# A change to a kernel

A Trainium2 kernel in Tile for eight cores. Each change is traced through the code before it is run; then its result is given, and at the end why.

## The inputs

From the reference program:

~~~python
D_MODEL = 1024
BATCH = 1
SEQ = 512
DEPTH = 1
RET_HEADS = 8
RET_DK = 64
RET_DV = 128
DN_HEADS = 8
DN_DK = 128
DN_DV = 128
CHUNK = 128
SHORT_CONV = 4
FFN_CONV = 3
D_FF = 2816
ROPE_BASE = 10000.0
EPS = 1e-6
GN_EPS = 1e-5
RET_QK = RET_HEADS * RET_DK
RET_V = RET_HEADS * RET_DV
DN_QK = DN_HEADS * DN_DK
DN_V = DN_HEADS * DN_DV
SPLITS = (RET_QK, RET_QK, RET_V, RET_V, DN_QK, DN_QK, DN_V, DN_V, DN_HEADS, DN_HEADS, D_MODEL, D_MODEL)
D_IN = sum(SPLITS)
DN_CONV_CH = 2 * DN_QK + DN_V
kernel_name = "retention_gated_deltanet_convffn_hybrid"
_drawn_inputs = setup_float32
def setup_float32(seed: int = 0) -> dict:
    key = jax.random.key(0)
    ks = jax.random.split(key, 20)
    f32 = jnp.float32
    nrm = lambda k, shape, s: jax.random.normal(k, shape, f32) * s
    dt = jnp.exp(jax.random.uniform(ks[6], (DEPTH, DN_HEADS), f32, np.log(1e-3), np.log(1e-1)))
    return {
        "x": jax.random.normal(ks[0], (BATCH, SEQ, D_MODEL), f32),
        "g_mix": 1.0 + nrm(ks[1], (DEPTH, D_MODEL), 0.05),
        "w_in": nrm(ks[2], (DEPTH, D_MODEL, D_IN), D_MODEL ** -0.5),
        "ret_norm_g": 1.0 + nrm(ks[3], (DEPTH, RET_V), 0.05),
        "dn_conv_w": nrm(ks[4], (DEPTH, SHORT_CONV, DN_CONV_CH), SHORT_CONV ** -0.5),
        "dn_a_log": jnp.log(jax.random.uniform(ks[5], (DEPTH, DN_HEADS), f32, 1.0, 16.0)),
        "dn_dt_bias": dt + jnp.log(-jnp.expm1(-dt)),
        "dn_norm_g": 1.0 + nrm(ks[7], (DEPTH, DN_DV), 0.05),
        "w_ret_br": nrm(ks[8], (DEPTH, RET_V, D_MODEL), RET_V ** -0.5),
        "w_dn_br": nrm(ks[9], (DEPTH, DN_V, D_MODEL), DN_V ** -0.5),
        "w_o": nrm(ks[10], (DEPTH, D_MODEL, D_MODEL), D_MODEL ** -0.5),
        "g_ffn": 1.0 + nrm(ks[11], (DEPTH, D_MODEL), 0.05),
        "w_up": nrm(ks[12], (DEPTH, D_MODEL, 2 * D_FF), D_MODEL ** -0.5),
        "ffn_conv_w": nrm(ks[13], (DEPTH, FFN_CONV, 2 * D_FF), FFN_CONV ** -0.5),
        "ffn_conv_b": nrm(ks[14], (DEPTH, 2 * D_FF), 0.01),
        "w_down": nrm(ks[15], (DEPTH, D_FF, D_MODEL), D_FF ** -0.5),
        "g_final": 1.0 + nrm(ks[16], (D_MODEL,), 0.05),
    }
def setup_float32(seed=0):
    import zlib
    import numpy as np
    out = dict(_drawn_inputs(seed))
    spreads = {}
    factors = {'ret_norm_g': 3.634, 'dn_norm_g': 3.374, 'ffn_conv_b': 8.0}
    for name, (base, spread) in spreads.items():
        noise = np.random.default_rng([zlib.crc32(name.encode()), seed]).standard_normal(out[name].shape)
        drawn = base * np.exp(spread * noise) if base else spread * noise
        out[name] = __import__('jax').numpy.asarray(drawn.astype(out[name].dtype))
    for name, factor in factors.items():
        out[name] = (out[name] * factor).astype(out[name].dtype)
    return out
def setup_inputs():
    return {k: jnp.asarray(v).astype(jnp.bfloat16) for k, v in setup_float32(0).items()}
~~~

## The kernel

This version passes the check below. Parts that the changes do not touch are left out, as marked.

~~~python
import numpy as np
import ml_dtypes
import concourse.bass as bass
from concourse import mybir
BF = mybir.dt.bfloat16
F32 = mybir.dt.float32
ACTF = mybir.ActivationFunctionType
ALU = mybir.AluOpType
NPB = ml_dtypes.bfloat16
T = 512
D = 1024
C = 128
NCH = 4
EPS = 1e-6
GN_EPS = 1e-5
# ... lines 16 to 20 left out
    return {"w_down": (None, ("core_a", "core_b", "hbm"), None)}
def _consts():
    i = np.arange(128)
    ident = np.eye(128)
    fold = (i[:, None] % 64 == i[None, :] % 64).astype(np.float64)
    tri = (i[None, :] >= i[:, None]).astype(np.float64)
    tri_after = (i[None, :] < i[:, None]).astype(np.float64)
    up_incl = np.where(i[None, :] >= i[:, None], 0.0, -1e30)
    up_strict = np.where(i[None, :] > i[:, None], 0.0, -1e30)
    lo_strict_pos = -up_strict.T
    def blk(s):
        return i // s
    bd = (blk(16)[:, None] == blk(16)[None, :]).astype(np.float64)
    offs = []
    for s in (16, 32, 64):
        same = blk(2 * s)[:, None] == blk(2 * s)[None, :]
        offs.append((same & (blk(s)[:, None] < blk(s)[None, :])).astype(np.float64))
    cb = np.concatenate([ident, np.ones((128, 128)), tri, tri_after, up_incl, up_strict, lo_strict_pos, bd, *offs, fold], axis=1)
    return cb.astype(np.float32).astype(NPB)
def _head_tables():
    i = np.arange(128, dtype=np.float64)
    t = np.arange(T, dtype=np.float64)
    inv = 10000.0 ** (-np.arange(0, 64, 2, dtype=np.float64) / 64)
    ang = t[None, :] * inv[:, None]
    cos = np.concatenate([np.cos(ang), np.cos(ang)], axis=0)
    sin = np.concatenate([-np.sin(ang), np.sin(ang)], axis=0)
    rot = np.concatenate([cos, sin], axis=0)
    tabs = []
    for h in range(8):
        lg = np.log(1.0 - 2.0 ** (-5.0 - h))
        xi = np.exp(lg * (t % 128 + 1.0))
        rotq = rot * xi[None, :]
        rotk = rot * 64.0 ** -0.5
        dm = np.where(i[None, :] >= i[:, None], np.exp(-lg * (i[:, None] + 1.0)), 0.0)
        zeta = np.exp(lg * (127.0 - i))[:, None]
        cd = np.full((128, 1), np.exp(lg * 128))
        tabs.append(np.concatenate([rotq, rotk, dm, zeta, cd], axis=1))
    return np.stack(tabs).reshape(8 * 128, -1).astype(np.float32)
HT_W = 512 * 2 + 128 + 2
def kernel(tc, ins, outs):
    nc = tc.nc
    V, S, P, PE, SY = nc.vector, nc.scalar, nc.gpsimd, nc.tensor, nc.sync
    pid = SY.partition_id()
    pid_g = P.partition_id()
    x = ins["x"][0]
    w_in = ins["w_in"][0]
    cb_d = nc.inline_tensor(_consts(), name="cbt")
    ht_d = nc.inline_tensor(_head_tables(), name="htt")
    out = outs[0][0]
    with tc.sbuf_pool(name="sb", bufs=1) as sb, tc.psum_pool(name="ps", bufs=5) as psp, tc.psum_pool(name="psf", bufs=3) as psf, tc.manual_schedule(engines={mybir.EngineType.Activation}):
        def ps(name, shape=(128, 512), dt=F32):
            return psp.tile(list(shape), dt, name=name, tag="ps")
        def pf_(name, shape=(128, 512), dt=F32):
            return psf.tile(list(shape), dt, name=name, tag="psf")
        def t_(name, shape, dt=BF, tag=None):
            return sb.tile(list(shape), dt, name=name, tag=tag or name)
        xs = t_("xs", [128, 4, D])
        wt = {}
        for n in ("dk", "dq", "dv", "rq", "rk", "rv", "rg", "dz", "gr", "gd"):
            wt[n] = t_("w_" + n, [128, 8, 128])
# ... lines 81 to 87 stand in the diff
        xo = t_("xo", [64, D])
        w_ret = t_("w_ret", [128, 8, D])
        w_dn = t_("w_dn", [128, 8, D])
        w_o = t_("w_o", [128, 8, D])
        w_up = t_("w_up", [128, 8, 2 * FFC])
        w_dw = t_("w_dw", [128, 3, D])
# ... lines 94 to 110 stand in the diff
        P.dma_start(out=rowB[1:2, :], in_=ins["dn_norm_g"][0:1, :])
        P.dma_start(out=rowB[2:10, :], in_=ins["g_ffn"][0].rearrange("(k p) -> k p", p=128))
        P.dma_start(out=rowB[10:18, :], in_=ins["g_final"].rearrange("(k p) -> k p", p=128))
        SY.dma_start(out=wt["rq"][:, :, 0:64], in_=win(0, 64))
        SY.dma_start(out=wt["rk"][:, :, 0:64], in_=win(512, 64))
        SY.dma_start(out=ht[:], in_=ht_d[bass.ds(pid * 128, 128), :])
        SY.dma_start(out=wt["rv"][:], in_=win(1024, 128))
        SY.dma_start(out=wt["rg"][:], in_=win(2048, 128))
        SY.dma_start(out=wt["dz"][:], in_=win(6144, 128))
        SY.dma_start(out=wt["gr"][:], in_=win(7184, 128))
        SY.dma_start(out=wt["gd"][:], in_=win(8208, 128))
        SY.dma_start(out=xo[:], in_=x[bass.ds(pid * 64, 64), :])
        SY.dma_start(out=w_ret[:], in_=ins["w_ret_br"][0].rearrange("(k p) c -> p k c", p=128))
        SY.dma_start(out=w_dn[:], in_=ins["w_dn_br"][0].rearrange("(k p) c -> p k c", p=128))
        SY.dma_start(out=w_o[:], in_=ins["w_o"][0].rearrange("(k p) c -> p k c", p=128))
        for hf in range(2):
            SY.dma_start(out=w_up[:, :, hf * FFC:(hf + 1) * FFC],
                         in_=ins["w_up"][0][:, bass.ds(pid * FFC + hf * FF, FFC)].rearrange("(k p) c -> p k c", p=128))
            P.dma_start(out=frows[3 * hf:3 * hf + 3, :], in_=ins["ffn_conv_w"][0][:, bass.ds(pid_g * FFC + hf * FF, FFC)])
            P.dma_start(out=frows[6 + hf:7 + hf, :], in_=ins["ffn_conv_b"][0:1, bass.ds(pid_g * FFC + hf * FF, FFC)])
        wdn_src = ins["w_down"][0]
        SY.dma_start(out=w_dw[:, 0:2, :], in_=wdn_src[0:256, :].rearrange("(k p) c -> p k c", p=128))
        SY.dma_start(out=w_dw[0:96, 2, :], in_=wdn_src[256:352, :])
        ident, onesb, tri, tri_after, mUi, mUs, mLs, mBD, mO0, mO1, mO2, fold = (cb[:, 128 * n:128 * n + 128] for n in range(12))
        mOff = [mO0, mO1, mO2]
        epst = {}
        for e in (EPS, EPS * 128.0, GN_EPS):
            epst[e] = t_(f"eps{len(epst)}", [128, 1], F32)
            P.memset(epst[e][:], e)
        def rsq(dst, src, tmp, scale, eps):
            S.activation(tmp, src, ACTF.Ln, scale=scale, bias=epst[eps][0:tmp.shape[0]])
            S.activation(dst, tmp, ACTF.Exp, scale=-0.5)
        def load_lnexp():
            S.preload_act_table_set("natural_log_exp_and_others")
        def load_silu():
            S.preload_act_table_set("silu_and_others")
        def b4(m):
            return m.unsqueeze(1).broadcast_to([128, 4, 128])
        def c4(tl):
            return tl.rearrange("p (c i) -> p c i", c=4)
        s_g = t_("s_g", [128, 8, 2, 64])
        r_g = t_("r_g", [128, 8, 2, 64])
        s_r = t_("s_r", [128, 8, 64])
        r_r = t_("r_r", [128, 8, 64])
        s_d = t_("s_d", [128, 8, 64])
        r_d = t_("r_d", [128, 8, 64])
        def a2a(cc, dst, src, k):
# ... lines 158 to 196 stand in the diff
                    PE.matmul(p[:], w(k), uT[:, k, :], start=(k == 0), stop=(k == 7))
                return p
            pzz = pf_("pzz", [128, 2, 4])
            for c in range(4):
                for k in range(8):
                    PE.matmul(pzz[:, :, c], uT[:, k, c * 128:(c + 1) * 128], wba[:, k, :], start=(k == 0), stop=(k == 7))
            nea = t_("nea", [128, 1], F32)
            S.activation(nea[:], sc2[:, 0:1], ACTF.Exp)
            zc = t_("zc", [128, 2, 4], F32)
            dtb = t_("dtb", [128, 1], F32)
            V.tensor_copy(dtb[:], sc2[:, 1:2])
            V.tensor_scalar(zc[:, 0, :], pzz[:, 0, :], dtb[:], None, ALU.add)
            V.tensor_copy(zc[:, 1, :], pzz[:, 1, :])
            za = t_("zabs", [128, 2, 4], F32)
            S.activation(za[:], zc[:], ACTF.Abs)
            S.activation(za[:], za[:], ACTF.Exp, scale=-1.0)
            S.activation(za[:], za[:], ACTF.Ln, bias=1.0)
            gl = t_("gl", [128, 2, 4], F32)
            V.scalar_tensor_tensor(gl[:, 0, :], zc[:, 0, :], 0.0, za[:, 0, :], ALU.max, ALU.add)
            V.tensor_scalar(gl[:, 0, :], gl[:, 0, :], nea[:], -1.0, ALU.mult, ALU.mult)
            V.scalar_tensor_tensor(gl[:, 1, :], zc[:, 1, :], 0.0, za[:, 1, :], ALU.min, ALU.subtract)
            hl = t_("hl", [128, 2, 2, 4])
            nhl = t_("nhl", [128, 2, 2, 4])
            V.tensor_copy(hl[:, 0], gl[:])
            V.tensor_tensor(hl[:, 1], gl[:], hl[:, 0], ALU.subtract)
            V.tensor_scalar(nhl[:], hl[:], -1.0, None, ALU.mult)
            xp = {}
            def conv_in(j, n):
                p = projT(lambda k: wt[n][:, k, :], "pj")
                xp[n] = t_("xp_" + n, [128, 3 + T])
# ... lines 227 to 232 stand in the diff
                src = (nhl if neg else hl)[:, s, w, :].unsqueeze(2).broadcast_to([128, 4, 128])
                PE.matmul(c4(p[:]), lhs, src, **kw)
            def decay(name, mask, row_b, col_neg, col_b, scale):
                p = pf_("p" + name)
                PE.matmul(c4(p[:]), ident, b4(mask), start=True, stop=False)
                for s in range(2):
                    colc(p, s, 0, col_neg, tri, start=False, stop=False)
                    if col_b:
                        colc(p, s, 1, True, ident, start=False, stop=False)
                for c in range(4):
                    for s in range(2):
                        if row_b:
                            rowc(p, s, 1, c, ident, start=False, stop=False)
                        rowc(p, s, 0, c, tri, start=False, stop=(s == 1 and c == 3))
# ... lines 247 to 252 stand in the diff
            for s in range(2):
                PE.matmul(pc[:, 1, :], tri, hl[:, s, 0, :], start=(s == 0), stop=False)
                PE.matmul(pc[:, 1, :], ident, hl[:, s, 1, :], start=False, stop=(s == 1))
            for s in range(2):
                PE.matmul(pc[:, 2, :], ident, hl[:, s, 1, :], start=(s == 0), stop=(s == 1))
            for s in range(2):
# ... lines 259 to 298 stand in the diff
                    PE.transpose(p[:, c, :], src[:, c * 128:(c + 1) * 128], ident)
                return p
            def bc(col):
                return col.unsqueeze(2).broadcast_to([128, 4, 128])
            def cs(c):
                return slice(c * 128, (c + 1) * 128)
            R = {}
            def f_swap():
                for n in ("rq", "rk"):
                    P.tensor_copy(wt[n][:, :, 64:96], wt[n][:, :, 32:64])
                    P.tensor_copy(wt[n][:, :, 96:128], wt[n][:, :, 0:32])
            def f_rq():
                p = projT(lambda k: wt["rq"][:, k, :], "prq", pf_)
                R["tq"] = t_("tq", [128, T])
                V.tensor_tensor(R["tq"][:], p[:], ht[:, 0:512], ALU.mult)
            def f_rk():
                p = projT(lambda k: wt["rk"][:, k, :], "prk", pf_)
                R["rk"] = t_("rk", [128, T])
                V.tensor_tensor(R["rk"][:], p[:], ht[:, 512:1024], ALU.mult)
            def f_fold():
                p = pf_("pfq")
                PE.matmul(p[:], fold, R["tq"][:], start=True, stop=True)
                R["rq"] = t_("rq", [128, T])
                S.copy(R["rq"][:], p[:])
            def f_rv():
                p = pf_("prv", [128, 4, 128])
                for t in range(4):
                    for k in range(8):
                        PE.matmul(p[:, t, :], uT[:, k, t * 128:(t + 1) * 128], wt["rv"][:, k, :], start=(k == 0), stop=(k == 7))
                mu = t_("mu", [128, 4], F32)
                V.reduce_sum(mu[:], p[:], axis=mybir.AxisListType.X)
                V.tensor_scalar(mu[:], mu[:], 1.0 / 128, None, ALU.mult)
                R["rv"] = t_("rv", [128, 4, 128])
                V.tensor_tensor(R["rv"][:], p[:], bc(mu[:]), ALU.subtract)
            def f_kz():
                p = tp4(R["rk"], pf_)
                R["kz"] = t_("kz", [128, 4, 128])
                S.activation(R["kz"][:], p[:], ACTF.Copy, scale=ht[:, 1152:1153])
            def f_sc():
                p = pf_("psc")
                for c in range(4):
                    PE.matmul(p[:, cs(c)], R["rk"][:, cs(c)], R["rq"][:, cs(c)], start=True, stop=True)
                R["sc"] = t_("sc", [128, T])
                V.tensor_tensor(c4(R["sc"][:]), c4(p[:]), b4(ht[:, 1024:1152]), ALU.mult)
            def f_st():
                p = pf_("pSr", [128, 3, 128])
                Sr = [None]
                for c in range(3):
                    PE.matmul(p[:, c, :], R["kz"][:, c, :], R["rv"][:, c, :], start=True, stop=True)
                for c in range(3):
                    s = t_(f"Sr{c}", [128, 128])
                    if c == 0:
                        V.tensor_copy(s[:], p[:, 0, :])
                    else:
                        V.scalar_tensor_tensor(s[:], Sr[c][:], ht[:, 1153:1154], p[:, c, :], ALU.mult, ALU.add)
                    Sr.append(s)
                R["Sr"] = Sr
            def f_pr():
                p = pf_("pr")
                for c in range(4):
# ... lines 359 to 372 stand in the diff
                    p = projT(lambda k: wt[n][:, k, :], "pgt", pf_)
                    th = t_("th_" + n, [128, T], tag={"gr": "sq_dv", "gd": "sqdq"}[n])
                    S.activation(th[:], p[:], ACTF.Tanh, scale=0.5)
                    P.tensor_scalar(s_g[:, :, j, :], th[:].rearrange("p (s i) -> p s i", s=8), 0.5, 0.5, ALU.mult, ALU.add)
                return go
            parB = t_("parB", [128, 18], F32)
            def f_par():
# ... lines 380 to 404 stand in the diff
            for l in range(3):
# ... lines 406 to 413 stand in the diff
                if evn[0] % 2:
                    V.tensor_copy(dst, p)
                else:
                    S.copy(dst, p)
            def mm4(name, *terms):
                p = ps("ms")
                for c in range(4):
                    for n, (l, r) in enumerate(terms):
                        lh = ident if l is None else l[:, cs(c)]
                        rh = ident if r is None else r[:, cs(c)]
                        PE.matmul(p[:, cs(c)], lh, rh, start=(n == 0), stop=(n == len(terms) - 1))
                return p
            pairs = {}
            def mmc(name, *terms):
                p = mm4(name, *terms)
                key = name[1:].rstrip("T") if name[0] != "A" else name.rstrip("T")
                tag = {"A2": "w_dk", "A4": "w_dq", "2": "w_dv", "4": "jk0", "8": "jk1"}.get(key)
                if tag:
                    if key not in pairs:
                        pairs[key] = t_("pair" + key, [128, 2, T], tag=tag)
                    o = pairs[key][:, int(name[0] == "X" or name[-1] == "T"), :]
                else:
                    o = t_(name, [128, T])[:]
                ev(o, p[:])
# ... lines 438 to 465 stand in the diff
                    Tm2 = mmc(f"Tm{l}", (Xm, W))
                    Xn = mmc(f"Xm{l}", (W, Xm))
                    Tm = Tm2
# ... lines 469 to 485 stand in the diff
                for cc_ in range(2):
# ... lines 487 to 493 stand in the diff
                PE.matmul(pM[:, cs(c)], uw[:, c, 128:256], kdec[:, c, :], start=True, stop=True)
            for c in range(1, 4):
                PE.matmul(pQ[:, cs(c)], uw[:, c, 128:256], at[:, cs(c)], start=True, stop=True)
            QW = t_("QW", [128, T])
            MT = t_("MT", [128, 3, 128])
            for c in range(1, 3):
                V.scalar_tensor_tensor(MT[:, c, :], ident, cols[:, 3, c:c + 1], pM[:, cs(c)], ALU.mult, ALU.subtract)
            St = [None]
            for c in range(3):
                p = ps("pS", [128, 128])
                PE.matmul(p[:], kdec[:, c, :], uw[:, c, 0:128], start=True, stop=(c == 0))
                if c:
                    PE.matmul(p[:], MT[:, c, :], St[c][:], start=False, stop=True)
                s = t_(f"St{c}", [128, 128])
                S.copy(s[:], p[:])
                St.append(s)
                if c == 0:
                    V.tensor_tensor(QW[:, 128:], qd[:, 128:], pQ[:, 128:], ALU.subtract)
            po = ps("po")
            for c in range(4):
# ... lines 514 to 535 stand in the diff
        s_y = t_("s_y", [128, 2, 8, 4, 64], tag="uT")
        s_o = t_("s_o", [64, D], tag="vk")
        r_o = t_("r_o", [64, 8, D], tag="w_ret")
        m1 = t_("m1", [128, 8, 64], F32, tag="LT")
        def tokmm(name, w, rhs):
            p = ps(name, [128, 8, 64])
            for d in range(8):
                for k in range(8):
                    PE.matmul(p[:, d, :], w[:, k, d * 128:(d + 1) * 128], rhs[:, k, :], start=(k == 0), stop=(k == 7))
            return p
        yr = tokmm("yr", w_ret, r_r)
        V.tensor_tensor(m1[:], yr[:], r_g[:, :, 0, :], ALU.mult)
        with tc.collective(replica_groups=GROUPS, shared_outs=[r_u[:], r_y[:], r_o[:]], sems=4) as cc:
            pf = ps("pf", [128, 3, 8], BF)
            for i, (o, n) in enumerate(FTILES):
                PE.transpose(pf[0:n, i, :], frows[:, o:o + n], ident[0:8, 0:8])
            fpar = t_("fpar", [128, 3, 8], F32)
            V.tensor_copy(fpar[:, 0:2, :], pf[:, 0:2, :])
            V.tensor_copy(fpar[0:96, 2, :], pf[0:96, 2, :])
            pxo = ps("pxo", [128, 8, 64], BF)
            for k in range(8):
                PE.transpose(pxo[:, k, :], xo[:, k * 128:(k + 1) * 128], ident[0:64, 0:64])
            xoT = t_("xoT", [128, 8, 64], F32, tag="eG")
            S.copy(xoT[:], pxo[:])
            yd = tokmm("yd", w_dn, r_d)
            m2 = t_("m2", [128, 8, 64], F32, tag="LTb")
            V.tensor_tensor(m2[:], yd[:], r_g[:, :, 1, :], ALU.mult)
            mg = t_("mg", [128, 8, 64], tag="tq")
            V.tensor_tensor(mg[:], m1[:], m2[:], ALU.add)
            ph = tokmm("ph", w_o, mg)
            hT = t_("hT", [128, 8, 64], F32, tag="tmpA")
            V.tensor_tensor(hT[:], ph[:], xoT[:], ALU.add)
            def rstd64(src, name):
                sq = t_("q_" + name, [128, 8, 64], tag="sqdq")
                S.activation(sq[:], src, ACTF.Square)
                pn = ps("pn64", [128, 64])
                for k in range(8):
                    PE.matmul(pn[:], onesb, sq[:, k, :], start=(k == 0), stop=(k == 7))
                r = t_("rr_" + name, [128, 64], F32)
                rsq(r[:], pn[:], r[:], 1.0 / D, EPS)
                return r[:].unsqueeze(1).broadcast_to([128, 8, 64])
            hg = t_("hg", [128, 8, 64], F32, tag="tmpB")
            P.tensor_tensor(hg[:], hT[:], parB[:, 2:10].unsqueeze(2).broadcast_to([128, 8, 64]), ALU.mult)
            s_u = t_("s_u", [128, 8, 64], tag="rq")
            r2 = rstd64(hT[:], "h")
            V.tensor_tensor(s_u[:], hg[:], r2, ALU.mult)
            inc = cc.remote_dma_broadcast_einops(r_u[:].rearrange("p r k i -> p r (k i)"), s_u[:].rearrange("p k i -> p (k i)"), remote_sem=cc.sems[0], repeat="R p f -> S p R f")
            cc.wait_inc(cc.sems[0], inc, acquire=[r_u[:]])
            load_silu()
            act = t_("act", [128, 3, T])
            for i, (o, n) in enumerate(FTILES):
                cv = []
                a0p = t_(f"a0_{i}", [128, 2, T], F32, tag=("tmpA2", "ht", "tmpB2")[i])
                for hf in range(2):
                    p = ps("pup")
                    for k in range(8):
                        PE.matmul(p[0:n].rearrange("p (r i) -> p r i", r=8), w_up[:, k, hf * FFC + o:hf * FFC + o + n], r_u[:, :, k, :], start=(k == 0), stop=(k == 7))
                    a0 = a0p[:, hf, :]
                    S.activation(a0[0:n], p[0:n], ACTF.Identity, scale=fpar[0:n, i, 3 * hf + 2:3 * hf + 3], bias=fpar[0:n, i, 6 + hf:7 + hf])
                    V.scalar_tensor_tensor(a0[0:n, 1:], p[0:n, 0:T - 1], fpar[0:n, i, 3 * hf + 1:3 * hf + 2], a0[0:n, 1:], ALU.mult, ALU.add)
                    V.scalar_tensor_tensor(a0[0:n, 2:], p[0:n, 0:T - 2], fpar[0:n, i, 3 * hf:3 * hf + 1], a0[0:n, 2:], ALU.mult, ALU.add)
                    cv.append(a0)
                sg = t_(f"sg{i}", [128, T], tag=("A", "AT", "at")[i])
                S.activation(sg[0:n], cv[0][0:n], ACTF.Silu)
                V.tensor_tensor(act[0:n, i, :], cv[1][0:n], sg[0:n], ALU.mult)
            for hf in range(2):
                for dd in range(4):
                    d = 4 * hf + dd
                    p = ps("pdn")
                    for i, (o, n) in enumerate(FTILES):
                        PE.matmul(p[:], w_dw[0:n, i, d * 128:(d + 1) * 128], act[0:n, i, :], start=(i == 0), stop=(i == 2))
                    ev(s_y[:, hf, :, dd, :], p[:].rearrange("p (s i) -> p s i", s=8))
                a2a(cc, r_y[:, hf].rearrange("p r d i -> p r (d i)"), s_y[:, hf].rearrange("p r d i -> p r (d i)"), 1 + hf)
            load_lnexp()
            yo = t_("yo", [128, 8, 64], F32, tag="Lb")
            for hf in range(2):
                p = ps("psum", [128, 4, 64])
                for r in range(8):
                    PE.matmul(p[:], ident, r_y[:, hf, r, :, :], start=(r == 0), stop=(r == 7))
                V.tensor_tensor(yo[:, 4 * hf:4 * hf + 4, :], p[:], hT[:, 4 * hf:4 * hf + 4, :], ALU.add)
            yg = t_("yg", [128, 8, 64], F32, tag="tmpC")
            P.tensor_tensor(yg[:], yo[:], parB[:, 10:18].unsqueeze(2).broadcast_to([128, 8, 64]), ALU.mult)
            r3 = rstd64(yo[:], "y")
            ob = t_("ob", [128, 8, 64], tag="rk")
            V.tensor_tensor(ob[:], yg[:], r3, ALU.mult)
            pot = ps("pot", [64, 8, 128], BF)
            for k in range(8):
                PE.transpose(pot[:, k, :], ob[:, k, :], ident)
            V.tensor_copy(s_o[:], pot[:].rearrange("p k c -> p (k c)"))
            inc = cc.remote_dma_broadcast_einops(r_o[:], s_o[:], remote_sem=cc.sems[3], repeat="R p f -> S p R f")
            cc.wait_inc(cc.sems[3], inc, acquire=[r_o[:]])
        SY.dma_start(out=out.rearrange("(r p) c -> p r c", p=64), in_=r_o[:])
~~~

## The check

Each version is built for the chip and then run in the instruction-level simulator with its race detector on. The run must end, and the outputs must be finite and agree with the reference within bounds. A version can fail by a data race, a semaphore race, a deadlock, NaN or inf, wrong values, a read of memory that it has not written, or a refusal by the build. The simulator fills memory that was never written with NaN and refuses most reads of bytes that still belong to an earlier tile. Tile gives a tile its slot at its first write; tiles of one tag take their slots in the order in which the code first writes them, while other ready work may be reordered; a deadlock over slots is found when the kernel is built.

## Change 1, to the kernel above

~~~diff
--- before.py
+++ after.py
@@ -81,7 +81,8 @@
         wba = t_("wba", [128, 8, 2])
         cb = t_("cb", [128, 12 * 128])
         ht = t_("ht", [128, HT_W], F32)
-        rowA = t_("rowA", [20, 128])
+        rowG = t_("rowG", [8, 128])
+        rowC = t_("rowC", [12, 128])
         rowB = t_("rowB", [18, 128])
         frows = t_("frows", [8, FFC])
         sc2 = t_("sc2", [128, 2])
@@ -94,17 +95,18 @@
         def win(off, width):
             return w_in[:, bass.ds(pid * width + off, width)].rearrange("(k p) c -> p k c", p=128)
         xr = x.rearrange("(t p) d -> p t d", p=128)
+        S.preload_act_table_set("natural_log_exp_and_others")
+        S.dma_start(out=rowG[:], in_=ins["g_mix"][0].rearrange("(k p) -> k p", p=128))
         S.dma_start(out=cb[:, 0:256], in_=cb_d[:, 0:256])
         for t in range(4):
             SY.dma_start(out=xs[:, t, :], in_=xr[:, t, :])
-        S.dma_start(out=rowA[12:20, :], in_=ins["g_mix"][0].rearrange("(k p) -> k p", p=128))
-        P.dma_start(out=rowA[0:12, :], in_=ins["dn_conv_w"][0].rearrange("k (j h c) -> k j h c", j=3, h=8)[:, :, bass.ds(pid_g, 1), :])
+        P.dma_start(out=rowC[:], in_=ins["dn_conv_w"][0].rearrange("k (j h c) -> k j h c", j=3, h=8)[:, :, bass.ds(pid_g, 1), :])
         P.dma_start(out=sc2[:, 0:1], in_=ins["dn_a_log"][0:1, bass.ds(pid_g, 1)].broadcast_to([128, 1]))
         P.dma_start(out=sc2[:, 1:2], in_=ins["dn_dt_bias"][0:1, bass.ds(pid_g, 1)].broadcast_to([128, 1]))
+        SY.dma_start(out=cb[:, 256:], in_=cb_d[:, 256:])
         SY.dma_start(out=wba[:, :, 0:1], in_=w_in[:, bass.ds(pid + 7176, 1)].rearrange("(k p) c -> p k c", p=128))
         SY.dma_start(out=wba[:, :, 1:2], in_=w_in[:, bass.ds(pid + 7168, 1)].rearrange("(k p) c -> p k c", p=128))
         SY.dma_start(out=wt["dk"][:], in_=win(4096, 128))
-        S.dma_start(out=cb[:, 256:], in_=cb_d[:, 256:])
         SY.dma_start(out=wt["dq"][:], in_=win(3072, 128))
         SY.dma_start(out=wt["dv"][:], in_=win(5120, 128))
         P.dma_start(out=rowB[0:1, :], in_=ins["ret_norm_g"][0:1, bass.ds(pid_g * 128, 128)])
@@ -158,39 +160,49 @@
             inc = cc.remote_dma_broadcast_einops(dst, src, remote_sem=cc.sems[k], rearrange="R p S f -> S p R f")
             cc.wait_inc(cc.sems[k], inc, acquire=[dst])
         with tc.collective(replica_groups=GROUPS, shared_outs=[r_g[:], r_r[:], r_d[:]], sems=3) as cc:
-            load_lnexp()
             uT = t_("uT", [128, 8, T])
             xn = t_("xn", [128, 4, D])
-            ss = t_("ss", [128, 4], F32)
-            parA = t_("parA", [128, 20], F32)
+            ss = [t_(f"ss{t}", [128, 1], F32) for t in range(4)]
+            rs = [t_(f"rs{t}", [128, 1], F32) for t in range(4)]
+            parG = t_("parG", [128, 8], F32)
+            parC = t_("parC", [128, 12], F32)
+            def sumsq(t):
+                jk = sb.tile([128, D], BF, name="jk", tag=f"jk{t % 2}")
+                if t % 2 == 0:
+                    S.activation(jk[:], xs[:, t, :], ACTF.Square, accum_out=ss[t][:])
+                else:
+                    V.scalar_tensor_tensor(jk[:], xs[:, t, :], 1.0, xs[:, t, :], ALU.mult, ALU.mult, accum_out=ss[t][:])
+            def xnorm(t):
+                rsq(rs[t][:], ss[t][:], rs[t][:], 1.0 / D, EPS)
+                V.tensor_scalar(xn[:, t, :], xs[:, t, :], rs[t][:], None, ALU.mult)
+            sumsq(0)
+            xnorm(0)
+            sumsq(1)
+            sumsq(2)
+            xnorm(1)
+            xnorm(2)
+            sumsq(3)
+            xnorm(3)
+            pp = pf_("pp", [128, 8], BF)
+            PE.transpose(pp[:], rowG[:], ident[0:8, 0:8])
+            V.tensor_copy(parG[:], pp[:])
             for h in range(2):
-                rs = t_(f"rs{h}", [128, 2], F32)
-                for t in (2 * h, 2 * h + 1):
-                    jk = sb.tile([128, D], BF, name="jk", tag=f"jk{t % 2}")
-                    if t % 2 == 0:
-                        S.activation(jk[:], xs[:, t, :], ACTF.Square, accum_out=ss[:, t:t + 1])
-                    else:
-                        V.scalar_tensor_tensor(jk[:], xs[:, t, :], 1.0, xs[:, t, :], ALU.mult, ALU.mult, accum_out=ss[:, t:t + 1])
-                rsq(rs[:], ss[:, 2 * h:2 * h + 2], rs[:], 1.0 / D, EPS)
-                for t in (2 * h, 2 * h + 1):
-                    V.tensor_scalar(xn[:, t, :], xs[:, t, :], rs[:, t - 2 * h:t - 2 * h + 1], None, ALU.mult)
-                if h == 0:
-                    pp = pf_("pp", [128, 20], BF)
-                    PE.transpose(pp[:], rowA[:], ident[0:20, 0:20])
-                    V.tensor_copy(parA[:], pp[:])
                 for k4 in range(2):
                     pt = ps("pt", [128, 4, 256], BF)
-                    for kk in range(4):
-                        for tt in range(2):
+                    for tt in range(2):
+                        for kk in range(4):
                             k = 4 * k4 + kk
                             PE.transpose(pt[:, kk, tt * 128:(tt + 1) * 128], xn[:, 2 * h + tt, k * 128:(k + 1) * 128], ident)
                     for kk in range(4):
                         k = 4 * k4 + kk
                         dst = uT[:, k, h * 256:(h + 1) * 256]
-                        if kk % 2 == 0:
-                            S.activation(dst, pt[:, kk, :], ACTF.Copy, scale=parA[:, 12 + k:13 + k])
+                        if kk == 1 or (kk == 3 and k4 == 0):
+                            S.activation(dst, pt[:, kk, :], ACTF.Copy, scale=parG[:, k:k + 1])
                         else:
-                            V.tensor_scalar(dst, pt[:, kk, :], parA[:, 12 + k:13 + k], None, ALU.mult)
+                            V.tensor_scalar(dst, pt[:, kk, :], parG[:, k:k + 1], None, ALU.mult)
+            ppc = pf_("ppc", [128, 12], BF)
+            PE.transpose(ppc[:], rowC[:], ident[0:12, 0:12])
+            V.tensor_copy(parC[:], ppc[:])
             def projT(w, name, pool=ps):
                 p = pool(name)
                 for k in range(8):
@@ -227,6 +239,8 @@
                 P.memset(xp[n][:, 0:3], 0.0)
                 (S.copy if n != "dq" else V.tensor_copy)(xp[n][:, 3:], p[:])
             conv_in(1, "dk")
+            load_silu()
+            conv_in(0, "dq")
             def rowc(p, s, w, c, rhs, **kw):
                 PE.matmul(p[:, c * 128:(c + 1) * 128], hl[:, s, w, c:c + 1].broadcast_to([128, 128]), rhs, **kw)
             def colc(p, s, w, neg, lhs, **kw):
@@ -247,6 +261,35 @@
                 e = t_(name, [128, T], F32)
                 S.activation(e[:], p[:], ACTF.Exp, scale=scale)
                 return e
+            y = {}
+            def conv(j, n):
+                pcv = ps("pcv")
+                for k in range(4):
+                    dg = t_(f"dg_{n}{k}", [128, 128])
+                    P.tensor_scalar(dg[:], ident, parC[:, 3 * k + j:3 * k + j + 1], None, ALU.mult)
+                    PE.matmul(pcv[:], dg[:], xp[n][:, k:k + T], start=(k == 0), stop=(k == 3))
+                y[n] = t_("y_" + n, [128, T])
+                S.activation(y[n][:], pcv[:], ACTF.Silu)
+            conv(1, "dk")
+            conv(0, "dq")
+            load_lnexp()
+            ones_q = t_("ones_q", [128, 128])
+            P.memset(ones_q[:], 128.0)
+            def l2_sum(n, ones):
+                sq = t_("sq_" + n, [128, T], tag="sq" + n)
+                V.tensor_tensor(sq[:], y[n][:], y[n][:], ALU.mult)
+                p = ps("pl2")
+                PE.matmul(p[:], ones, sq[:], start=True, stop=True)
+                return p
+            def l2_fin(n, p, eps):
+                e = t_("e_" + n, [128, T], F32, tag={"dk": "jk1", "dq": "jk0"}[n])
+                r = t_("r_" + n, [128, T])
+                rsq(r[:], p[:], e[:], 1.0, eps)
+                V.tensor_tensor(y[n][:], y[n][:], r[:], ALU.mult)
+                return y[n]
+            pk = l2_sum("dk", onesb)
+            LTb = decay("LTb", mUs, True, True, False, 1.0)
+            kT = l2_fin("dk", pk, EPS)
             pc = pf_("pc", [128, 4, 4])
             for s in range(2):
                 PE.matmul(pc[:, 0, :], tri_after, hl[:, s, 0, :], start=(s == 0), stop=(s == 1))
@@ -259,40 +302,8 @@
                 PE.matmul(pc[:, 3, :], onesb, hl[:, s, 0, :], start=(s == 0), stop=(s == 1))
             cols = t_("cols", [128, 4, 4], F32)
             S.activation(cols[:], pc[:], ACTF.Exp)
-            LTb = decay("LTb", mUs, True, True, False, 1.0)
-            conv_in(0, "dq")
-            Lb = decay("Lb", mLs, False, True, True, -1.0)
-            LT = decay("LT", mUi, False, True, False, 1.0)
-            pG = pf_("pG")
-            for c in range(4):
-                for s in range(2):
-                    rowc(pG, s, 0, c, tri, start=(s == 0), stop=(s == 1))
-            eG = t_("eG", [128, T], F32)
-            S.activation(eG[:], pG[:], ACTF.Exp)
-            conv_in(2, "dv")
-            load_silu()
-            y = {}
-            for j, n in ((1, "dk"), (0, "dq"), (2, "dv")):
-                pcv = ps("pcv")
-                for k in range(4):
-                    dg = t_(f"dg_{n}{k}", [128, 128])
-                    P.tensor_scalar(dg[:], ident, parA[:, 3 * k + j:3 * k + j + 1], None, ALU.mult)
-                    PE.matmul(pcv[:], dg[:], xp[n][:, k:k + T], start=(k == 0), stop=(k == 3))
-                y[n] = t_("y_" + n, [128, T])
-                S.activation(y[n][:], pcv[:], ACTF.Silu)
-            load_lnexp()
-            ones_q = t_("ones_q", [128, 128])
-            P.memset(ones_q[:], 128.0)
-            def l2(n, ones, eps):
-                sq = t_("sq_" + n, [128, T], tag="sq" + n)
-                V.tensor_tensor(sq[:], y[n][:], y[n][:], ALU.mult)
-                p = ps("pl2")
-                PE.matmul(p[:], ones, sq[:], start=True, stop=True)
-                e = t_("e_" + n, [128, T], F32, tag={"dk": "jk1", "dq": "jk0"}[n])
-                r = t_("r_" + n, [128, T])
-                rsq(r[:], p[:], e[:], 1.0, eps)
-                V.tensor_tensor(y[n][:], y[n][:], r[:], ALU.mult)
-                return y[n]
+            pq = l2_sum("dq", ones_q[:])
+            qT = l2_fin("dq", pq, EPS * 128.0)
             def tp4(src, pool=ps):
                 p = pool("ptp", [128, 4, 128], BF)
                 for c in range(4):
@@ -359,14 +370,12 @@
                     PE.matmul(p[:, cs(c)], R["rv"][:, c, :], R["sc"][:, cs(c)], start=True, stop=(c == 0))
                     if c:
                         PE.matmul(p[:, cs(c)], R["Sr"][c][:], R["rq"][:, cs(c)], start=False, stop=True)
-                R["pr"] = t_("prs", [128, T], F32, tag="ht")
-                V.tensor_copy(R["pr"][:], p[:])
+                R["pr"] = p
             def f_gate(n, g):
                 def go():
                     p = projT(lambda k: wt[n][:, k, :], "pz", pf_)
                     R[n] = t_("zs_" + n, [128, T])
                     S.activation(R[n][:], p[:], ACTF.Silu)
-                    P.tensor_scalar(R[n][:], R[n][:], parB[:, g:g + 1], None, ALU.mult)
                 return go
             def f_merge(n, j):
                 def go():
@@ -380,25 +389,51 @@
                 pp = pf_("ppB", [128, 18], BF)
                 PE.transpose(pp[:], rowB[:], ident[0:18, 0:18])
                 V.tensor_copy(parB[:], pp[:])
-            fills = [f_swap, f_par, f_rq, f_rk, f_rv, f_fold, f_kz, f_sc, f_st, load_silu, f_gate("dz", 1), f_gate("rg", 0), f_pr, f_merge("gr", 0), f_merge("gd", 1)]
+            def f_dv():
+                conv_in(2, "dv")
+            def f_decay():
+                R["LT"] = decay("LT", mUi, False, True, False, 1.0)
+                pG = pf_("pG")
+                for c in range(4):
+                    for s in range(2):
+                        rowc(pG, s, 0, c, tri, start=(s == 0), stop=(s == 1))
+                R["eG"] = t_("eG", [128, T], F32)
+                S.activation(R["eG"][:], pG[:], ACTF.Exp)
+            def finish(p, zg, g, eps, dst, name):
+                sq = t_("fsq_" + name, [128, T], tag="sqdk")
+                S.activation(sq[:], p[:], ACTF.Square)
+                pn = ps("pn")
+                PE.matmul(pn[:], onesb, sq[:], start=True, stop=True)
+                r = t_("fr_" + name, [128, T], F32, tag={"r": "w_dk", "d": "w_dq"}[name])
+                m = t_("fm_" + name, [128, T])
+                V.scalar_tensor_tensor(m[:], p[:], parB[:, g:g + 1], zg[:], ALU.mult, ALU.mult)
+                rsq(r[:], pn[:], r[:], 1.0 / 128, eps)
+                V.tensor_tensor(dst, m[:], r[:], ALU.mult)
+            def f_gx():
+                a2a(cc, r_g[:].rearrange("p r j i -> p r (j i)"), s_g[:].rearrange("p r j i -> p r (j i)"), 0)
+            def f_ret():
+                finish(R["pr"], R["rg"], 0, GN_EPS, s_r[:].rearrange("p s i -> p (s i)"), "r")
+                a2a(cc, r_r[:], s_r[:], 1)
+            def f_convv():
+                conv(2, "dv")
+            fills = [f_rq, f_rk, f_decay, load_silu, f_convv, f_gate("rg", 0), f_gate("dz", 1), f_merge("gr", 0), f_merge("gd", 1), load_lnexp, f_gx, f_fold, f_rv, f_kz, f_sc, f_st, f_pr, f_ret]
             def F(n=1):
                 for _ in range(n):
                     if fills:
                         fills.pop(0)()
-            F(2)
-            kT = l2("dk", onesb, EPS)
-            F(1)
+            f_swap()
+            f_par()
+            f_dv()
             pg = ps("pg")
             for c in range(4):
                 PE.matmul(pg[:, cs(c)], kT[:, cs(c)], kT[:, cs(c)], start=True, stop=True)
             AT = t_("AT", [128, T])
-            A = t_("A", [128, T])
             Ad = t_("Ad", [128, T])
             AdT = t_("AdT", [128, T])
             V.tensor_tensor(AT[:], pg[:], LTb[:], ALU.mult)
             V.tensor_tensor(c4(AdT[:]), c4(AT[:]), b4(mBD), ALU.mult)
-            V.tensor_tensor(A[:], pg[:], Lb[:], ALU.mult)
-            V.tensor_tensor(c4(Ad[:]), c4(A[:]), b4(mBD), ALU.mult)
+            pad = tp4(AdT)
+            S.copy(c4(Ad[:]), pad[:])
             X1 = t_("X1", [128, T])
             V.tensor_tensor(c4(X1[:]), b4(ident), c4(AdT[:]), ALU.subtract)
             AO = []
@@ -406,8 +441,7 @@
                 a = t_(f"AO{l}", [128, T])
                 P.tensor_tensor(c4(a[:]), c4(AT[:]), b4(mOff[l]), ALU.mult)
                 AO.append(a)
-            qT = l2("dq", ones_q[:], EPS * 128.0)
-            F(1)
+            F(2)
             evn = [0]
             def ev(dst, p):
                 evn[0] += 1
@@ -438,28 +472,27 @@
                 return o
             A2 = mmc("A2", (AdT, Ad))
             A2T = mmc("A2T", (Ad, AdT))
-            kn = tp4(kT)
-            vk = t_("vk", [128, 4, 256])
-            kdec = t_("kdec", [128, 4, 128])
-            F(1)
+            F(2)
             A4 = mmc("A4", (A2T, A2))
             X2 = mmc("X2", (A2, X1), (None, X1))
             A4T = mmc("A4T", (A2, A2T))
             T2 = mmc("T2", (X1, A2), (X1, None))
-            V.tensor_tensor(vk[:, :, 128:256], kn[:], bc(cols[:, 1, :]), ALU.mult)
-            V.tensor_tensor(kdec[:], kn[:], bc(cols[:, 0, :]), ALU.mult)
-            F(1)
+            F(2)
+            kn = tp4(kT)
+            vk = t_("vk", [128, 4, 256])
+            kdec = t_("kdec", [128, 4, 128])
             A8 = mmc("A8", (A4T, A4))
             X4 = mmc("X4", (A4, X2), (None, X2))
             T4 = mmc("T4", (X2, A4), (X2, None))
             F(1)
+            V.tensor_tensor(vk[:, :, 128:256], kn[:], bc(cols[:, 1, :]), ALU.mult)
+            V.tensor_tensor(kdec[:], kn[:], bc(cols[:, 0, :]), ALU.mult)
             Tm = mmc("T8", (X4, A8), (X4, None))
             Xm = mmc("X8", (A8, X4), (None, X4))
-            vn = tp4(y["dv"])
-            F(1)
+            F(2)
             for l in range(3):
                 p = mm4("v", (AO[l], Tm))
-                W = t_(f"W{l}", [128, T], tag=("xp_dk", "xp_dq", "xp_dv")[l])
+                W = t_(f"W{l}", [128, T], tag=("xp_dk", "xp_dq", "W2")[l])
                 V.tensor_tensor(c4(W[:]), b4(ident), c4(p[:]), ALU.subtract)
                 F(1)
                 if l < 2:
@@ -469,17 +502,19 @@
                 else:
                     Xn = mmc(f"Xm{l}", (W, Xm))
                 if l == 0:
+                    vn = tp4(y["dv"])
                     V.tensor_tensor(vk[:, :, 0:128], vn[:], bc(cols[:, 2, :]), ALU.mult)
                 if l == 1:
                     pa = ps("pa")
                     for c in range(4):
                         PE.matmul(pa[:, cs(c)], kT[:, cs(c)], qT[:, cs(c)], start=True, stop=True)
                     at = t_("at", [128, T])
-                    V.tensor_tensor(at[:], pa[:], LT[:], ALU.mult)
+                    V.tensor_tensor(at[:], pa[:], R["LT"][:], ALU.mult)
                     qd = t_("qd", [128, T])
-                    V.tensor_tensor(qd[:], qT[:], eG[:], ALU.mult)
-                F(1)
+                    V.tensor_tensor(qd[:], qT[:], R["eG"][:], ALU.mult)
+                F(2)
                 Xm = Xn
+            F(len(fills))
             uw = t_("uw", [128, 4, 256])
             for c2 in range(2):
                 p = ps("puw", [128, 2, 256])
@@ -487,7 +522,6 @@
                     c = 2 * c2 + cc_
                     PE.matmul(p[:, cc_, :], Xm[:, cs(c)], vk[:, c, :], start=True, stop=True)
                 ev(uw[:, 2 * c2:2 * c2 + 2, :], p[:])
-            F(1)
             pM = ps("pM")
             pQ = ps("pQ")
             for c in range(1, 3):
@@ -514,22 +548,7 @@
                 PE.matmul(po[:, cs(c)], uw[:, c, 0:128], at[:, cs(c)], start=True, stop=(c == 0))
                 if c:
                     PE.matmul(po[:, cs(c)], St[c][:], QW[:, cs(c)], start=False, stop=True)
-            F(len(fills))
-            def finish(p, zg, eps, dst, name):
-                sq = t_("fsq_" + name, [128, T], tag="sqdk")
-                S.activation(sq[:], p[:], ACTF.Square)
-                pn = ps("pn")
-                PE.matmul(pn[:], onesb, sq[:], start=True, stop=True)
-                r = t_("fr_" + name, [128, T], F32, tag={"r": "w_dk", "d": "w_dq"}[name])
-                m = t_("fm_" + name, [128, T])
-                V.tensor_tensor(m[:], p[:], zg[:], ALU.mult)
-                rsq(r[:], pn[:], r[:], 1.0 / 128, eps)
-                V.tensor_tensor(dst, m[:], r[:], ALU.mult)
-            load_lnexp()
-            a2a(cc, r_g[:].rearrange("p r j i -> p r (j i)"), s_g[:].rearrange("p r j i -> p r (j i)"), 0)
-            finish(R["pr"], R["rg"], GN_EPS, s_r[:].rearrange("p s i -> p (s i)"), "r")
-            a2a(cc, r_r[:], s_r[:], 1)
-            finish(po, R["dz"], EPS, s_d[:].rearrange("p s i -> p (s i)"), "d")
+            finish(po, R["dz"], 1, EPS, s_d[:].rearrange("p s i -> p (s i)"), "d")
             a2a(cc, r_d[:], s_d[:], 2)
         r_u = t_("r_u", [128, 8, 8, 64], tag="xs")
         r_y = t_("r_y", [128, 2, 8, 4, 64], tag="xn")
~~~

### Trace

1. Hunks in order.
 - Tiles: `rowA` [20,128] splits into `rowG` [8,128] and `rowC` [12,128].
 - Loads: the table preload and the `rowG` load lead on ScalarE; `cb[:, 256:]` moves to the SY queue.
 - Norm: four `ss{t}` and four `rs{t}` tiles replace `ss` and two `rs`; `parG`/`parC` replace `parA`; the transpose loops are swapped and evacuation redistributed.
 - Convolutions: `conv(1)` and `conv(0)` move early, under silu; `l2` splits into `l2_sum` and `l2_fin`.
 - `Lb`, `A` are removed; `LT`, `eG` go to `f_decay`; `dv` goes to `f_dv` and `f_convv`.
 - `R["pr"]` becomes a PSUM tile; the parB factor moves into `finish`.
 - `fills` is reordered to 18 entries; `W2` gets its own tag; `Ad` comes from a transpose.
 - Two exchanges move into fills.

2. Are the rows still right? `rowC` takes `k (j h c)` at one h, so row 3k+j, and `parC[:, 3 * k + j:3 * k + j + 1]` picks row 0 for k=0,j=0 and row 11 for k=3,j=2. `parG[:, k:k + 1]` picks g_mix chunk k, which is `rowG` row k. The transposes use `ident[0:8, 0:8]` and `ident[0:12, 0:12]`, with even bf16 counts 8 and 12, so every half-word pairs, as the Trainium skill asks of two-byte transposes.

3. Norm, by hand. t=0: ACT Square into `jk0`, `ss0`; Ln/Exp into `rs0`; DVE writes `xn[:,0]`. t=1: DVE with `jk1`. t=2 reuses `jk0` after t=0's only writer. t=3 reuses `jk1`. Each `xnorm(t)` follows its `sumsq(t)`; `epst` is memset earlier in the text. `pt` is 4×256 bf16 = 2048 bytes, one bank; tt=0 then tt=1 covers all columns before the copies. DVE and ACT share that bank, and the two-engine ordering of the bank is generated.

4. Activation tables, since ScalarE keeps program order. Preload lnexp; Exp/Abs/Ln for the gates; S.copy of dk; `load_silu()`; Silu twice; `load_lnexp()`; `LTb` Exp, `rsq`, `cols`, `rsq`. Fills: `f_decay` (Exp) comes before `load_silu`; then `f_convv`, two gates, two Tanh merges; then `load_lnexp` before `f_ret`. Every Exp stands in lnexp and every Silu in silu. The order holds.

5. Fill counts. After AO: rq, rk. After A2T: decay, load_silu. Then convv, rg. Then dz. Before the loop: gr, gd. l=0: load_lnexp; gx, fold. l=1: rv; kz, sc. l=2: st; pr, ret. That is 18, so `F(len(fills))` runs none. `y["dv"]` is written at convv, and `vn = tp4(y["dv"])` runs at l=0. `R["LT"]`, `R["eG"]` exist before l=1. `f_swap()` and `f_par()` run before `f_rq` and before `parB` is read. No name is read early.

6. Could slots lock? `psf` has 3: `f_pr`'s tile is held only to the next entry, `f_ret`, whose `pn` is from `ps`. `ps` has 5: `kn` stays live over A8, X4, T4, three tiles, then its two DVE reads free it. `pk` is live over `decay`, which uses `psf`.
 SBUF tags: `jk1` serves sumsq, `e_dk`, pair 8; `jk0` serves sumsq, `e_dq`, pair 4, with lifetimes disjoint. `w_dk` serves the weight, pair A2 (last read before A8), then `fr_r` at l=2. `w_dq` serves the weight, pair A4, then `fr_d`. `w_dv` is read by `f_dv` ahead of pair 2. No cycle.

7. Is the `Ad` replacement equal? `A` fed only `Ad`; AO uses `AT`. `pad = tp4(AdT)` transposes each 128 block, the same block-diagonal matrix up to rounding. `finish` reads `p` from PSUM, `zg` from SBUF and `parB` as scalar: one PSUM tensor input, legal on VectorE. Columns 0 and 1 of `parB` are the ret and dn norms. Values stand.

8. Do the early exchanges stall? `f_gx` sends `s_g` after both merges wrote it, and every core reaches it in the same order, sending ahead of its wait. `r_g`, `r_r`, `r_d` hold own tags. Nothing in the printed lines makes a send depend on a later wait.

9. Does SBUF still hold? Space was already heavily shared, so bytes per partition, each tag rounded to 32.
 - `xs` 8192, ten weights 20480, `wba` 32, `cb` 3072, `ht` 4640, rows 768, `frows` 704, `sc2` 32, `xo` 2048: 39968.
 - `w_ret`, `w_dn`, `w_o` 49152, `w_up` 11264, `w_dw` 6144, eps 96: 106624.
 - Exchange tiles 8192, `uT` and `xn` 16384: 131200.
 - `ss`, `rs` 256, `parG`/`parC` 96, `jk0`/`jk1` 4096, gate scalars 224, `xp` 3168: 139040.
 - `LTb`, `LT`, `eG` 6144, and `Lb` 2048, since `yo` still names `tag="Lb"`: 147232.
 - `dg` 3072, `y` 3072, `ones_q` 256, three sq tags 3072, `r_dk`/`r_dq` 2048, `cols` 64: 158816.
 - tq, rq, rk, rv, kz, sc 6144, `mu` 32, `Sr` 768, `zs` 2048, `parB` 96: 167904.
 - AT, Ad, AdT, X1, and "A", still claimed by `sg0`, 5120; AO 3072; `W2` 1024; Tm/Xm 5120; `A8` 1024: 183264.
 - `vk`, `kdec`, `at`, `qd`, `uw` 7168; `QW`, `MT`, `St` 2560; `fm` 2048: 195040.
 - tmpA, tmpB, tmpC 6144; tmpA2, tmpB2 8192; `act` 3072; `fpar` 96; `rr` 512: 213056.

10. The Trainium skill's SBUF page gives 224 KiB less a 16 KiB descriptor carveout, about 208 KiB, that is 212992. The sum is 64 bytes above. The version before was 1440 lower (`W2` 1024, a row tile 256, small statistics 160): 211616, which fits. Removing `Lb` and `A` frees nothing, because `yo` and `sg0` keep those tags. Without rounding the total falls by about 550 and fits, so the finding hangs on the rounding to 32 bytes and on the exact size of the carveout.

11. Weighing. Data flow, table order, slots and exchanges close. The one open place is space: at the stated limit and rounding the pool exceeds SBUF by 64 bytes, a refusal at build, met before anything runs. The margin is small, and the limit is stated only approximately, so a pass remains nearly as likely; there the riskiest access is `R["pr"] = p`, closed by `f_ret` following `f_pr` at once. The forecast leans to a refusal for space.

Verdict before the run: the build refuses it (chance of passing: 48 in 100).

### Result

The version was refused by the build.

~~~text
ValueError: Not enough space for pool "sb" with 208.0625 kb per partition, max_allocated=0 in MemoryType.SB. There was 207.8740234375 kb per partition left
Pool allocated at kernel.py:86
~~~

## Trying a fix

Steps 9 and 10 found it. Their 213056 bytes are the message's 208.0625 kb; the space left, 207.8740234375 kb, is 212863 bytes, so 193 are missing. `yo` alone holds tag `Lb` and `sg0` alone tag `A`; both must take tags whose earlier tiles are dead.

~~~diff
--- before.py
+++ after.py
@@ -615,5 +615,5 @@
                     V.scalar_tensor_tensor(a0[0:n, 2:], p[0:n, 0:T - 2], fpar[0:n, i, 3 * hf:3 * hf + 1], a0[0:n, 2:], ALU.mult, ALU.add)
                     cv.append(a0)
-                sg = t_(f"sg{i}", [128, T], tag=("A", "AT", "at")[i])
+                sg = t_(f"sg{i}", [128, T], tag=("Ad", "AT", "at")[i])
                 S.activation(sg[0:n], cv[0][0:n], ACTF.Silu)
                 V.tensor_tensor(act[0:n, i, :], cv[1][0:n], sg[0:n], ALU.mult)
@@ -627,5 +627,5 @@
                 a2a(cc, r_y[:, hf].rearrange("p r d i -> p r (d i)"), s_y[:, hf].rearrange("p r d i -> p r (d i)"), 1 + hf)
             load_lnexp()
-            yo = t_("yo", [128, 8, 64], F32, tag="Lb")
+            yo = t_("yo", [128, 8, 64], F32, tag="LTb")
             for hf in range(2):
                 p = ps("psum", [128, 4, 64])
~~~

The tags `Lb` and `A` vanish, 3072 bytes, leaving 209984 of 212863. `yo` follows `m2` in `LTb`, which `mg` has consumed long before; `sg0` follows `Ad`, last read for `A2T`. Both sizes match their slots, so neither tag grows and no wait cycle appears. The remaining risk is a second fault hidden by the refusal: the PSUM tile in `R["pr"]`, the reordered fills or the early exchanges. Their traced order looks sound, so a pass is likelier. Chance of passing: 80 in 100.

The patched version passed the check.

The pass confirms that the patch cures the shortage, by 3072 bytes, for the check; it was not run on a chip. The cause's "both must take tags" is too strong: by the arithmetic either retag alone clears the 193 missing bytes. Nothing of the change is given up; `yo` and `sg0` now also wait for the last reads of `m2` and `Ad`, uses that lie well before them.

## Why change 1 failed

Each tag of the `bufs=1` pool keeps its own slot, sized to its largest tile and padded to 32 bytes. That is the allocator's rule, and a slot goes only when the last tile naming its tag goes. Before the change the pool stood at 211616 bytes, below what is left for it: one row tile, fewer statistics tiles and `W2` in the slot of `xp_dv` kept it there.

On a chip. The build refuses this version, so no program exists and nothing reaches a chip.

The trace in hindsight. The forecast of a refusal was right. Steps 9 and 10 decided it: their total is exact, and step 10 names the orphaned tags ("`yo` and `sg0` keep those tags").

Step 11's "exceeds SBUF by 64 bytes" holds only at the limit it took from the page. The real space is 129 bytes smaller than the page's approximate 208 KiB, and no printed line explains those bytes.

The result settles the doubt over rounding: unrounded, about 212506 bytes would have fitted. It settles the limit too. The 352 columns of `FFC` were inferred, since its line is left out; the exact total bears that out.

The pass of the patched version bears out what the trace held of data flow, slots and exchanges, which the refusal had left untested.

To carry over. When a change deletes a tile from a nearly full `bufs=1` pool, search for later tiles that still name its tag: the slot is freed only when the last one goes. Then add every tag in padded bytes, and treat the page's 208 KiB as approximate.
